# A change to a kernel

A Trainium2 kernel in raw Bass. Each change is traced through the code before it is run; then its result is given, and at the end why.

## The inputs

From the reference program:

~~~python
D_MODEL = 1024
BATCH = 1
SEQ = 512
DEPTH = 1
D_MIX = D_MODEL
GDN_HEADS = 4
GDN_DK = 128
GDN_DV = 128
GDN_CONV = 4
GDN_CHUNK = 64
NSA_HEADS = 8
NSA_KV = 2
NSA_DH = 64
CMP_BLOCK = 32
CMP_STRIDE = 16
CMP_HIDDEN = 128
SEL_BLOCK = 64
SEL_TOPK = 16
WINDOW = 512
SEL_QCHUNK = 32
WIN_QBLOCK = 128
ROPE_THETA = 500000.0
ROPE_DIM = NSA_DH // 4
D_FF = 2816
EPS = 1e-6
NEG = -1e30
BIG = 1e30
W_GDN_QKV = GDN_HEADS * (2 * GDN_DK + GDN_DV)
W_GDN_Z = GDN_HEADS * GDN_DV
W_GDN_A = GDN_HEADS
W_GDN_B = GDN_HEADS
W_NSA_Q = NSA_HEADS * NSA_DH
W_NSA_KV = 2 * NSA_KV * NSA_DH
W_NSA_GATE = 3 * NSA_HEADS
D_IN = W_GDN_QKV + W_GDN_Z + W_GDN_A + W_GDN_B + W_NSA_Q + 3 * W_NSA_KV + W_NSA_GATE
kernel_name = "hybrid_gdn_nsa_macaron_block"
_drawn_inputs = setup_inputs
def setup_inputs(seed: int = 0) -> dict:
    key = jax.random.key(seed)
    ks = jax.random.split(key, 24)
    f32 = jnp.float32
    def nrm(k, shape, scale):
        return jax.random.normal(k, shape, f32) * scale
    def gain(k, shape):
        return 1.0 + 0.02 * jax.random.normal(k, shape, f32)
    dt = jnp.exp(jax.random.uniform(ks[9], (DEPTH, GDN_HEADS), f32) * (jnp.log(0.1) - jnp.log(0.001)) + jnp.log(0.001))
    return {
        "x": jax.random.normal(ks[0], (BATCH, SEQ, D_MODEL), f32),
        "ffn1_norm": gain(ks[1], (DEPTH, D_MODEL)),
        "ffn1_w_gate": nrm(ks[2], (DEPTH, D_MODEL, D_FF), D_MODEL ** -0.5),
        "ffn1_w_up": nrm(ks[3], (DEPTH, D_MODEL, D_FF), D_MODEL ** -0.5),
        "ffn1_w_down": nrm(ks[4], (DEPTH, D_FF, D_MODEL), D_FF ** -0.5),
        "mix_norm": gain(ks[5], (DEPTH, D_MODEL)),
        "w_in": nrm(ks[6], (DEPTH, D_MODEL, D_IN), D_MODEL ** -0.5),
        "gdn_conv_w": nrm(ks[7], (DEPTH, GDN_CONV, W_GDN_QKV), GDN_CONV ** -0.5),
        "gdn_a_log": jnp.log(jax.random.uniform(ks[8], (DEPTH, GDN_HEADS), f32, 1.0, 16.0)),
        "gdn_dt_bias": dt + jnp.log(-jnp.expm1(-dt)),
        "gdn_out_norm": gain(ks[10], (DEPTH, GDN_DV)),
        "cmp_pe_k": nrm(ks[11], (DEPTH, CMP_BLOCK, NSA_DH), 0.1),
        "cmp_w1_k": nrm(ks[12], (DEPTH, CMP_BLOCK * NSA_DH, CMP_HIDDEN), (CMP_BLOCK * NSA_DH) ** -0.5),
        "cmp_w2_k": nrm(ks[13], (DEPTH, CMP_HIDDEN, NSA_DH), CMP_HIDDEN ** -0.5),
        "cmp_pe_v": nrm(ks[14], (DEPTH, CMP_BLOCK, NSA_DH), 0.1),
        "cmp_w1_v": nrm(ks[15], (DEPTH, CMP_BLOCK * NSA_DH, CMP_HIDDEN), (CMP_BLOCK * NSA_DH) ** -0.5),
        "cmp_w2_v": nrm(ks[16], (DEPTH, CMP_HIDDEN, NSA_DH), CMP_HIDDEN ** -0.5),
        "w_out": nrm(ks[17], (DEPTH, D_MIX, D_MODEL), D_MIX ** -0.5),
        "ffn2_norm": gain(ks[18], (DEPTH, D_MODEL)),
        "ffn2_w_gate": nrm(ks[19], (DEPTH, D_MODEL, D_FF), D_MODEL ** -0.5),
        "ffn2_w_up": nrm(ks[20], (DEPTH, D_MODEL, D_FF), D_MODEL ** -0.5),
        "ffn2_w_down": nrm(ks[21], (DEPTH, D_FF, D_MODEL), D_FF ** -0.5),
        "final_norm": gain(ks[22], (D_MODEL,)),
    }
def setup_inputs(seed=0):
    import zlib
    import numpy as np
    out = dict(_drawn_inputs(seed))
    spreads = {}
    factors = {'ffn1_norm': 5.504,
     'mix_norm': 3.997,
     'gdn_out_norm': 6.431,
     'cmp_pe_k': 8.0,
     'cmp_pe_v': 25.089,
     'ffn2_norm': 7.949,
     'final_norm': 7.972}
    for name, (base, spread) in spreads.items():
        noise = np.random.default_rng([zlib.crc32(name.encode()), seed]).standard_normal(out[name].shape)
        drawn = base * np.exp(spread * noise) if base else spread * noise
        out[name] = __import__('jax').numpy.asarray(drawn.astype(out[name].dtype))
    for name, factor in factors.items():
        out[name] = (out[name] * factor).astype(out[name].dtype)
    return out
~~~

## The kernel

This version passes the check below. Parts that the changes do not touch are left out, as marked.

~~~python
from collections import namedtuple
from contextlib import ExitStack
import concourse.bass as bass
from concourse import mybir
from concourse.alu_op_type import AluOpType as ALU
ACT = mybir.ActivationFunctionType
F32 = mybir.dt.float32
F32R = mybir.dt.float32r
BF16 = mybir.dt.bfloat16
AX_X = mybir.AxisListType.X
P = 128
SEQ = 512
D_MODEL = 1024
KT = D_MODEL // P
TT = SEQ // P
D_FF = 2816
FT = D_FF // P
HALVES = (12, 10)
EPS = 1e-6
NEG = -1e30
GDN_HEADS, GDN_DK, CONV_TAPS, CHUNK = 4, 128, 4, 64
NSA_HEADS, NSA_KV, NSA_DH = 8, 2, 64
HPG = NSA_HEADS // NSA_KV
CMP_BLOCK, CMP_STRIDE, CMP_HIDDEN = 32, 16, 128
N_CMP = (SEQ - CMP_BLOCK) // CMP_STRIDE + 1
CMP_PAD = 32
SEL_BLOCK, SEL_TOPK, WINDOW = 64, 16, 512
ROPE_THETA, ROPE_DIM = 500000.0, NSA_DH // 4
# ... lines 29 to 35 stand in the diff
def columns(widths):
    at, out = 0, {}
    for name, w in widths:
        out[name] = (at, at + w)
        at += w
    return out, at
CONST_AT, CONST_N = columns(CONST_WIDTHS)
COMPACT = ("neg_chunk", "levels")
KEPT_AT, KEPT_N = columns([c for c in CONST_WIDTHS if c[0] not in COMPACT])
KEPT_RUNS = [("ident", "ones"), ("tri", "chunk_ones"), ("neg_causal", "neg_causal"), ("cos", "cmp_neg")]
PARAM_AT, PARAM_N = columns(PARAM_WIDTHS)
RING = 2
SLOT = 16 * P
HALF = 8 * P
PARTS = (8, 8, 6)
PLAIN = 3
DOWN = KT // 2
FFN_STEPS = FT + DOWN * len(PARTS)
MIX0 = FFN_STEPS
FULL_STEPS = 7
HALF0 = MIX0 + FULL_STEPS
HALF_STEPS = 7
HALVES_N = 2 * HALF_STEPS
CMP0 = HALF0 + HALF_STEPS
CMP_STEPS = 4
OUT0 = CMP0 + CMP_STEPS
OUT_STEPS = 4
FFN2_0 = OUT0 + OUT_STEPS
# ... lines 64 to 85 left out
    for half, tiles in enumerate(HALVES):
# ... lines 87 to 111 left out
CONV_EVACS = 2 * (FULL_STEPS - 1)
# ... lines 113 to 156 left out
TILE_AT = {t: n for n, t in enumerate(sorted(TILE_LAST, key=TILE_LAST.get))}
# ... lines 158 to 160 left out
def schedule():
    out, r = [], 0
    for n in range(HALVES_N):
        for g in range(len(KGROUPS)):
# ... lines 165 to 172 left out
            if g == 1 and 5 <= n <= 10:
                out.append(("rope", n - 5))
# ... lines 175 to 200 left out
def build(nc, dram, out):
    with ExitStack() as ctx:
# ... lines 203 to 205 left out
        def sem(name):
            return ctx.enter_context(nc.semaphore(name))
# ... lines 208 to 237 left out
        v_tok = sb("v_tok", TT * 4 * NSA_DH)[:, :].rearrange("p (t n) -> p t n", t=TT)
# ... lines 239 to 256 left out
        s_cmp = right("s_cmp", 2 * TT * HPG * CMP_PAD)[:, :].rearrange(
            "p (g t h n) -> p g t h n", g=2, t=TT, n=CMP_PAD)
# ... lines 259 to 266 left out
        bdv = right("bdv", 2 * HPG * NSA_DH)[:, :].rearrange("p (g n) -> p g n", g=2)
# ... lines 268 to 294 left out
        fold = sb("fold", CMP_PAD)[:, :]
        small = sb("small", TT * 32)[:, :].rearrange("p (t n) -> p t n", t=TT)
        kc = sb("kc", CMP_PAD)
        hid_k = sb("hid_k", 2 * CMP_PAD)
# ... lines 299 to 319 left out
        banks = [ctx.enter_context(nc.psum_tensor(f"bank{i}", [P, SEQ], F32)) for i in range(8)]
        def const(name):
            a, b = KEPT_AT[name]
            return consts[:, a:b]
# ... lines 324 to 326 left out
        ident, tri, ones = const("ident"), const("tri"), const("ones")[:, 0:1]
# ... lines 328 to 353 left out
        step_done = sem("step_done")
# ... lines 355 to 376 left out
        last_added = sem("last_added")
        last_sq = sem("last_sq")
        last_summed = sem("last_summed")
        last_ss = sem("last_ss")
        last_rms = sem("last_rms")
        last_rstd = sem("last_rstd")
        last_bc = sem("last_bc")
        head_sq = sem("head_sq")
        head_sum = sem("head_sum")
        norms_landed = sem("norms_landed")
        half_landed = sem("half_landed")
        first_hi = sem("first_hi")
        first_lo = sem("first_lo")
        ss_ready = sem("ss_ready")
        rms_ready = sem("rms_ready")
        rstd_ready = sem("rstd_ready")
        bc_ready = sem("bc_ready")
        h_raw_ready = sem("h_raw_ready")
        h_ready = sem("h_ready")
        hp_hi_ready = sem("hp_hi_ready")
        r_ready = sem("r_ready")
        z_silu = sem("z_silu")
        y_ready = sem("y_ready")
        out_landed = sem("out_landed")
        small_evac = sem("small_evac")
        proj_evac = sem("proj_evac")
        conv_step = sem("conv_step")
# ... lines 404 to 410 stand in the diff
        pads_set = sem("pads_set")
        compact_ready = sem("compact_ready")
        turned_ready = sem("turned_ready")
        fold_ready = sem("fold_ready")
        w1_landed = sem("w1_landed")
        half_hi = sem("half_hi")
        half_lo = sem("half_lo")
        half_done = sem("half_done")
        cmp_in_ready = sem("cmp_in_ready")
        cmp_scaled = sem("cmp_scaled")
        cmp_done = sem("cmp_done")
        e_ready = sem("e_ready")
        hid_ready = sem("hid_ready")
        small_t = sem("small_t")
        small_f = sem("small_f")
        kcvc_mm = sem("kcvc_mm")
        kc_ready = sem("kc_ready")
        bdv_ready = sem("bdv_ready")
        tiny_act = sem("tiny_act")
        tiny_dve = sem("tiny_dve")
        cum_mm = sem("cum_mm")
        gcl_ready = sem("gcl_ready")
        cmp_mm = sem("cmp_mm")
        cmp_dve = sem("cmp_dve")
        cmp_exp = sem("cmp_exp")
        cmp_pt = sem("cmp_pt")
        cmp_pt_evac = sem("cmp_pt_evac")
# ... lines 438 to 501 left out
        def dve_head_sum(dve, c):
# ... lines 503 to 505 left out
            dve.tensor_tensor(sq, sq, SQ_HEAD[c], ALU.add).then_inc(head_sum, 1)
        def dve_head_fold(dve):
            dve.wait_ge(head_sum, 3)
            dve.tensor_tensor(sq_sum[:, :], sq[:, 0, :], sq[:, 1, :], ALU.add).then_inc(head_sum, 1)
# ... lines 510 to 527 left out
        def sum_up(pe, src, first, last):
            for t in range(TT):
                mm = pe.matmul(banks[6][:, t:t + 1], src[:, t * P:(t + 1) * P], ones,
# ... lines 531 to 582 left out
        def dve_hb_sum(dve, f, b):
# ... lines 584 to 586 left out
            in0, in1, op = {3: (B12, HB_RAW[1], ALU.subtract), 5: (HB_RAW[2], B12, ALU.subtract),
                            4: (HB_RAW[1], hb_sum[:, 5], ALU.add), 6: (HB_RAW[0], hb_sum[:, 4], ALU.subtract)}[b]
# ... lines 589 to 765 left out
        def pe_last_sum(pe, half):
# ... lines 767 to 769 left out
            for src, first in ((sq_sum, True), (sq[:, 1, :], False)):
                if not first:
                    pe.wait_ge(last_sq, 2 * half + 2)
                for i in range(2):
                    t = 2 * half + i
                    mm = pe.matmul(out[:, i:i + 1], src[:, t * P:(t + 1) * P], ones,
# ... lines 776 to 784 left out
        def dve_last(dve):
            st = FFN[1][-1]
            def add(half, ab):
                k, t = 2 * st.at + ab, tok_half(half)
                dve.wait_ge(last_part, 2 * half + ab + 1)
                dve.scalar_tensor_tensor(x[:, k, t], last_bank(ab, half), 0.5, x[:, k, t], ALU.mult, ALU.add)\
# ... lines 791 to 802 left out
            add(0, 0)
            add(0, 1)
            add(1, 0)
            root(0)
            add(1, 1)
# ... lines 808 to 832 left out
        def pool_last(pool):
            for half in range(2):
                t = tok_half(half)
                pool.wait_ge(last_sq, 2 * half + 1)
                pool.tensor_tensor(sq_sum[:, t], sq_sum[:, t], sq[:, 0, t], ALU.add).then_inc(last_summed, 1)
# ... lines 838 to 868 left out
        def pool_weight_sums(pool, st):
# ... lines 870 to 875 left out
            pool.tensor_tensor(S[0], A[3], A[2], ALU.add).then_inc(s_sum, 1)
# ... lines 877 to 883 left out
        def pool_first_sums(pool, st):
# ... lines 885 to 888 left out
            pool.tensor_tensor(S[1], A[3], A[2], ALU.add).then_inc(s_early, 1)
# ... lines 890 to 896 left out
            pool.tensor_tensor(S[0], A[3], A[2], ALU.add).then_inc(s_sum, 4)
# ... lines 898 to 975 left out
        def dve_post(dve, st, part):
# ... lines 977 to 980 left out
            if part == 0:
                dve.wait_ge(p1_copied, st.s + 1)
                dve_c_free(dve, st)
                dve.tensor_tensor(c_sb[:, 0:TOK], u1, b[0][:, TOK:SEQ], ALU.add).then_inc(post_done, 1)
                dve.wait_ge(prod_done, 3 * st.s + 2)
                dve.tensor_tensor(u2, u1, b[1][:, 0:TOK], ALU.add).then_inc(post_done, 1)
            elif part == 1:
                dve.wait_ge(prod_done, 3 * st.s + 3)
                dve.wait_ge(post_done, n5 + 2)
                dve.tensor_tensor(u43.rearrange("p (b t) -> p b t", b=2), b[2].rearrange("p (b t) -> p b t", b=2),
                                  per_head(u2, 2), ALU.add).then_inc(post_done, 1)
                dve.wait_ge(post_done, n5 + 3)
                dve.tensor_tensor(c_sb[:, 3 * TOK:], u43[:, TOK:], b[2][:, 0:TOK], ALU.add).then_inc(post_done, 1)
            else:
                dve.wait_ge(step_done, splits(st.step) + 1)
                dve.tensor_tensor(c_sb[:, TOK:3 * TOK], u43, b[3], ALU.add).then_inc(post_done, 1)
# ... lines 997 to 1002 left out
        def dve_ffn(dve, f):
            for before, st, then in after(f)[PLAIN:]:
# ... lines 1005 to 1023 left out
                if isinstance(st, Down) and st is not FFN[1][-1]:
                    for ab in range(2):
                        k = 2 * st.at + ab
                        dve.wait_ge(step_done, splits(st.step) + 1)
                        dve.scalar_tensor_tensor(x[:, k, :], banks[4 * (st.step % 2) + ab][:, :], 0.5, x[:, k, :],
                                                 ALU.mult, ALU.add).then_inc(x_added, 1)
# ... lines 1030 to 1039 left out
        def pool_sums(pool, m):
            pool_clear(pool, m)
            for k in range(KT - 2 if m == 3 else KT - 1):
# ... lines 1043 to 1045 left out
                pool.tensor_tensor(sq_sum[:, :], sq_sum[:, :], sq[:, k % 2, :], ALU.add).then_inc(sq_summed, 1)
# ... lines 1047 to 1098 left out
        def half_of(ap3, g):
            return ap3[g * NSA_DH:(g + 1) * NSA_DH]
# ... lines 1101 to 1103 left out
        def rope_source(r):
            if r < 2:
                return z[:, r, :], nk_rot[:, r, :]
            return nq[:, r - 2, :], nq_rot[:, r - 2, :]
        def w1_landed_after(piece):
            return w1_landed if piece % 2 else raw_landed[0], 16 * (piece // 2 + 1 + (0 if piece % 2 else CMP_LOADS0))
        def sp_cmp(sp, piece):
            cols = half_cols(piece)
            sp.dma_start(raw[:, 0, cols], dram["w1"][piece // 2, :, cols]).then_inc(w1_landed_after(piece)[0], 16)
        def sp_mixer(sp):
            for m in range(FULL_STEPS):
                step = MIX0 + m
                sp.wait_ge(lo_ready, step - 1)
                if FULL_KIND[m] == "small":
                    sp.dma_start(raw[:, m % 2, 0:KT * P], dram["w_small"]).then_inc(raw_landed[m % 2], 16)
                else:
                    sp.dma_start(raw[:, m % 2, :], dram["w_in"][FULL_TILE[m], :, :])\
                      .then_inc(raw_landed[m % 2], 16)
            for s in range(HALF_STEPS):
                par = HALF_LOAD[s][0]
                if s < 2:
                    sp.wait_ge(lo_ready, HALF0 + s - 1)
                elif s == 2:
                    sp.wait_ge(half_lo, 2)
                else:
                    sp.wait_ge(half_lo, 2 * s)
                sp.dma_start(raw[:, par, :], dram["w_in"][HALF_TILE[s], :, :]).then_inc(raw_landed[par], 16)
                for piece in {2: (0, 1), 3: (2, 3, 4), 4: (5, 6, 7)}.get(s, ()):
                    if piece == 0:
                        sp.wait_ge(half_lo, 4)
# ... lines 1134 to 1139 stand in the diff
                else:
                    sp.wait_ge(lo_ready, splits(OUT0 + o) - 1)
                here = raw[:, o % 2, :].rearrange("p (b k n) -> p b k n", b=2, k=KT)
                rows = dram["w_out"][o, :, :].rearrange("p (b k n) -> p b k n", b=2, k=KT)
                sp.dma_start(here[:, :, 0:4, :], rows[:, :, 0:4, :]).then_inc(raw_landed[o % 2], 16)
                for g in range(2):
                    for r in range(2):
                        for b in range(2):
                            sp.dma_start(half_of(here, g)[:, b, 4 + r:8:2, :],
                                         rows[r * NSA_DH:(r + 1) * NSA_DH, b, 4 + 2 * g:6 + 2 * g, :])\
                              .then_inc(wout_landed[o % 2], 16)
        def act_split(act, step, cols=SLOT):
            par = step % RING
            if step == MIX0 + 1:
                cols = KT * P
            act.wait_ge(raw_landed[par], 16 * (step // RING + 1))
            act.wait_ge(step_done, splits(step) - 1)
            act.activation(w_hi[:, par, 0:cols], raw[:, par, 0:cols], ACT.Copy).then_inc(hi_ready, 1)
        def dve_split(dve, step, cols=SLOT):
            par = step % RING
            if step == MIX0 + 1:
                cols = KT * P
            dve.wait_ge(hi_ready, splits(step) + 1)
            dve.tensor_tensor(w_lo[:, par, 0:cols], raw[:, par, 0:cols], w_hi[:, par, 0:cols].bitcast(F32),
                              ALU.subtract).then_inc(lo_ready, 1)
        def act_half_split(act, n):
            par, loads = HALF_LOAD[n // 2]
            act.wait_ge(raw_landed[par], 16 * loads)
# ... lines 1168 to 1179 left out
        def pe_projection(pe):
# ... lines 1181 to 1191 left out
            for m in range(1, FULL_STEPS):
                par = m % 2
                pe.wait_ge(lo_ready, MIX0 + m + 1)
                if m == 2 or m >= 4:
                    pe.wait_ge(proj_evac, 2 * conv_pair(m - 2) + 2)
# ... lines 1197 to 1202 left out
                if m == 2:
                    pe.wait_ge(small_f, 1)
                    for t in range(TT):
                        mm = pe.transpose(banks[5][:, 32 * t:32 * (t + 1)],
                                          small_feat[0:32, t * P:(t + 1) * P], ident[0:32, 0:32])
                    mm.then_inc(small_t, 1)
                if 1 <= m - 1 <= 4:
                    for ab in range(2):
                        t = 2 * (m - 2) + ab
                        pe.wait_ge(kqv_sq, t + 1)
                        for tt in range(TT):
                            col = 2 * P + 16 * (t // 4) + 4 * tt + t % 4
                            if t < GDN_HEADS:
                                mm = pe.matmul(banks[6][:, col:col + 1], sq[:, ab, tt * P:(tt + 1) * P], ones,
                                               start=True, stop=True)
                                continue
                            for c in range(2):
                                tok = slice(tt * P + c * CHUNK, tt * P + (c + 1) * CHUNK)
                                mm = pe.matmul(banks[6][other_half(c), col:col + 1], sq[:, ab, tok], ones,
                                               start=True, stop=True)
                        mm.then_inc(l2_done, 1)
        def pe_half(pe, n, g):
            if g == 0:
                pe.wait_ge(half_lo, n + 1)
                if n == 0:
                    pe.wait_ge(proj_evac, CONV_EVACS - 2)
                if n in (2, 3):
                    pe.wait_ge(v_evac, n - 1)
                elif n in (4, 5):
# ... lines 1232 to 1239 stand in the diff
                    if n == 0 and (t, k) == (0, 0):
                        pe.wait_ge(proj_evac, CONV_EVACS)
                    tok, w = slice(t * P, (t + 1) * P), slice((4 * n + k) * 2 * P, (4 * n + k + 1) * 2 * P)
                    mm = three_pass(pe, banks[t][:, 0:2 * P], h_hi[:, 4 * n + k, tok], h_lo[:, 4 * n + k, tok],
                                    w_hi[:, 1, w], w_lo[:, 1, w], n == 0 and k == 0, n == 1 and k == 3)
                if b == KT:
                    mm.then_inc(half_done, 1)
                return
            for k in range(a, b):
                mm = three_pass(pe, banks[n % 2][:, :], *slot_w(1, (n % 2) * KT + k), h_hi[:, k, :], h_lo[:, k, :],
                                k == 0, k == KT - 1)
            if b == KT:
                mm.then_inc(half_done, 1)
        def act_half_end(act, n):
            kind, ab = HALF_KIND[n // 2], n % 2
            if kind == "v":
                if n == 1:
                    act.wait_ge(half_done, 2)
                    for t in range(TT):
                        act.activation(v_tok[:, t, :], banks[t][:, 0:2 * P], ACT.Copy, scale=rstd[:, t:t + 1])\
                           .then_inc(v_evac, 1)
            if n + 2 < HALVES_N:
                act_half_split(act, n + 2)
            if kind == "z":
                act.wait_ge(proj_evac, CONV_EVACS + n - 3)
                act.activation(z[:, n - 10, :], z[:, n - 10, :], ACT.Silu).then_inc(z_silu, 1)
        def dve_half_end(dve, n):
            kind, ab = HALF_KIND[n // 2], n % 2
            if kind != "v":
                dve.wait_ge(half_done, n + 1)
            if kind == "cmp":
                dve.wait_ge(kqv_ready, 12)
                pos = param("pe_k" if ab == 0 else "pe_v")
                dve.tensor_tensor(cmp_in[ab][:, 0, :], banks[ab][:, :], r_sb, ALU.mult).then_inc(cmp_scaled, 1)
                dve.wait_ge(cmp_scaled, n - 1)
                for r in (1, 0):
                    i = slice(r * CMP_STRIDE, (r + 1) * CMP_STRIDE)
                    if r == 0:
                        dve.wait_ge(cmp_in_ready, 2 * (n - 2) + 1)
                    dve.tensor_tensor(cmp_in[ab][:, r, :].rearrange("p (n i) -> p n i", i=CMP_STRIDE),
                                      cmp_in[ab][:, 0, :].rearrange("p (n i) -> p n i", i=CMP_STRIDE),
                                      pos[:, i].unsqueeze(1).to_broadcast([P, SEQ // CMP_STRIDE, CMP_STRIDE]),
                                      ALU.add).then_inc(cmp_in_ready, 1)
            elif kind == "rope_k":
                dve.tensor_tensor(z[:, ab, :], banks[ab][:, :], r_sb, ALU.mult).then_inc(proj_evac, 1)
            elif kind == "rope_q":
                dve.scalar_tensor_tensor(nq[:, n - 6, :], banks[ab][:, :], NSA_DH ** -0.5, r_sb, ALU.mult, ALU.mult)\
                   .then_inc(proj_evac, 1)
            elif kind == "z":
                dve.wait_ge(rope_ready, 2 if n < HALVES_N - 2 else 6)
# ... lines 1290 to 1312 stand in the diff
                    act.wait_ge(small_t, 1)
                    act.activation(small, banks[5][:, 0:P].rearrange("p (t n) -> p t n", t=TT),
                                   ACT.Copy).then_inc(small_evac, 1)
                if m + 2 < FULL_STEPS:
                    act_split(act, MIX0 + m + 2)
                elif m == FULL_STEPS - 2:
                    act_half_split(act, 0)
                    act_half_split(act, 1)
                if FULL_KIND[m] == "conv":
                    for ab in range(2):
                        t = 2 * conv_pair(m) + ab
                        act.wait_ge(conv_step, CONV_TAPS * (t + 1))
                        act.activation(kqv[:, t, :], cv[:, ab, :], ACT.Silu).then_inc(kqv_ready, 1)
                        if t < 2 * GDN_HEADS:
                            act.wait_ge(kqv_ready, t + 1)
                            if t >= 2:
                                act.wait_ge(l2_done, t - 1)
                            act.activation(sq[:, ab, :], kqv[:, t, :], ACT.Square).then_inc(kqv_sq, 1)
                if m == 5:
                    act_scalars(act)
        def dve_projection(dve):
            for m in range(FULL_STEPS):
                if FULL_KIND[m] == "conv":
                    dve.wait_ge(step_done, MIX0 + m + 1)
                    if m == 0:
                        dve.wait_ge(r_ready, 2)
                        dve.wait_ge(params_landed, 16)
                        dve.wait_ge(pads_set, 4)
                    for ab in range(2):
# ... lines 1342 to 1344 left out
                        dve.tensor_tensor(pre[:, ab, CONV_TAPS - 1:PRE], banks[2 * ab + m % 2][:, :], r_sb, ALU.mult)\
                           .then_inc(proj_evac, 1)
# ... lines 1347 to 1353 left out
                if FULL_KIND[m] == "small":
# ... lines 1355 to 1362 left out
                    for c in range(FOLDS):
                        rows = slice(c * CMP_PAD, (c + 1) * CMP_PAD)
                        dve.tensor_copy(fold[rows], ident[rows, rows]).then_inc(fold_ready, 1)
                if m == 2:
                    dve.wait_ge(small_evac, 1)
                    dve.tensor_tensor(tiny["apd"][:, :].rearrange("p (t h) -> p t h", t=TT), small[:, :, 0:4],
                                      per_head(param("dt_bias"), TT), ALU.add).then_inc(tiny_dve, 1)
                if FULL_KIND[m] == "conv":
                    for ab in range(2):
                        t = 2 * conv_pair(m) + ab
                        if t == CONV_EVACS - 1:
                            dve_chunk_sums(dve)
                        dve.wait_ge(proj_evac, t + 1)
                        if t >= 2:
                            dve.wait_ge(kqv_ready, t - 1)
                        for j in range(CONV_TAPS):
# ... lines 1379 to 1382 left out
                            else:
                                dve.wait_ge(conv_step, CONV_TAPS * t + j)
                                c = dve.scalar_tensor_tensor(cv[:, ab, :], tap, w, cv[:, ab, :],
                                                             ALU.mult, ALU.add)
# ... lines 1387 to 1408 left out
        def dve_scalars(dve):
# ... lines 1410 to 1414 left out
            dve.tensor_tensor(tiny["a_max"][:, :], tiny["a_max"][:, :], tiny["a_ln"][:, :], ALU.add)\
# ... lines 1416 to 1421 left out
            dve.tensor_scalar(sg_exp, sg_exp, 1.0, None, ALU.add).then_inc(tiny_dve, 1)
# ... lines 1423 to 1446 left out
        def pe_scalars(pe):
            pe.wait_ge(tiny_dve, 5)
            pe.matmul(banks[6][:, 288:304], tri, tiny["g"][:, :], start=True, stop=True)
            pe.matmul(banks[6][:, 304:320], const("chunk_ones"), tiny["g"][:, :], start=True, stop=True)\
              .then_inc(cum_mm, 1)
            for c in range(2):
                inside = const("chunk_ones")[:, c * CHUNK:c * CHUNK + 1]
# ... lines 1454 to 1459 left out
        def pe_cmp(pe, piece):
            c, part = piece // 2, piece % 2
            kv, par = c // 2, c % 2
            pe.wait_ge(*w1_landed_after(piece))
            if piece == 0:
# ... lines 1465 to 1467 left out
                for g in range(2):
                    pe.matmul(banks[2 + g][0:FOLDS * CMP_PAD, 0:2 * P], zero_bf[:, 0:FOLDS * CMP_PAD],
                              ident_bf[:, :].unsqueeze(1).to_broadcast([P, 2, P]), start=True, stop=False)
            for i in range(part * CMP_STRIDE // 2, (part + 1) * CMP_STRIDE // 2):
                for g in range(2):
                    taps = half_of(cmp_in[kv], g)[:, par, :].rearrange("p (n i) -> p i n", i=CMP_STRIDE)
                    rows = slice(CMP_PAD * (i % FOLDS), CMP_PAD * (i % FOLDS) + N_CMP)
                    mm = pe.matmul(banks[2 + g][rows, kv * P:(kv + 1) * P], taps[:, i, par:par + N_CMP],
                                   half_of(raw[:, 0, i * P:(i + 1) * P], g),
                                   start=False, stop=(piece == 2 * CMP_STEPS - 1 and i >= CMP_STRIDE - FOLDS))
            mm.then_inc(cmp_done, 1)
        def act_hid_parts(act):
            act.wait_ge(cmp_done, 2 * CMP_STEPS)
            for g in range(2):
                act.activation(hid_parts[0:FOLDS * CMP_PAD, g, :], banks[2 + g][0:FOLDS * CMP_PAD, 0:2 * P], ACT.Copy).then_inc(hid_parts_ready, 1)
        def pe_hid(pe):
            pe.wait_ge(hid_parts_ready, 2)
            pe.wait_ge(fold_ready, FOLDS)
            for kv in range(2):
                for g in range(2):
                    at = CMP_PAD * (2 * kv + g)
                    mm = pe.matmul(banks[3][:, 2 * P + at:2 * P + at + CMP_PAD], hid_parts[0:FOLDS * CMP_PAD, g, kv * P:(kv + 1) * P],
                                   fold[0:FOLDS * CMP_PAD], start=True, stop=True)
# ... lines 1491 to 1498 left out
        def pe_scores(pe, h):
            pe.wait_ge(kc_ready, 2)
            pe.wait_ge(bdv_ready, 8)
            pe.wait_ge(proj_evac, CONV_EVACS + 3 + h)
            for t in range(TT):
                for g in range(2):
                    o = (t * HPG + h) * CMP_PAD
                    mm = pe.matmul(banks[2 + g][:, o:o + CMP_PAD],
# ... lines 1507 to 1519 left out
        def pe_scalars(pe):
            pe.wait_ge(tiny_dve, 5)
            pe.matmul(banks[6][:, 288:304], tri, tiny["g"][:, :], start=True, stop=True)
            pe.matmul(banks[6][:, 304:320], const("chunk_ones"), tiny["g"][:, :], start=True, stop=True)\
              .then_inc(cum_mm, 1)
            for c in range(2):
                inside = const("chunk_ones")[:, c * CHUNK:c * CHUNK + 1]
# ... lines 1527 to 1532 left out
        def act_hid(act):
            act.wait_ge(hid_mm, 1)
            act.wait_ge(pads_set, 4)
            for g in range(2):
                act.activation(hid_k[:, g * CMP_PAD:g * CMP_PAD + N_CMP],
                               banks[3][:, 2 * P + CMP_PAD * g:2 * P + CMP_PAD * g + N_CMP], ACT.Silu)\
                   .then_inc(hid_ready, 1)
            for g in range(2):
                at = 2 * P + CMP_PAD * (2 + g)
                act.activation(hid_v[:, g, :].rearrange("p (h n) -> p h n", h=HPG)[:, :, 0:N_CMP],
                               per_head(banks[3][:, at:at + N_CMP], HPG), ACT.Silu).then_inc(hid_ready, 1)
        def dve_kcvc(dve):
            dve.wait_ge(kcvc_mm, 1)
            for g in range(2):
                rows = slice(g * NSA_DH, (g + 1) * NSA_DH)
                dve.tensor_copy(kc[rows, :], banks[2][rows, 64 + g * CMP_PAD:64 + (g + 1) * CMP_PAD])\
                   .then_inc(kc_ready, 1)
            for g in range(2):
                for h in range(HPG):
                    rows = slice(h * CMP_PAD, (h + 1) * CMP_PAD)
                    dve.tensor_copy(bdv[rows, g, h * NSA_DH:(h + 1) * NSA_DH],
                                    banks[2][rows, 128 + 64 * g:192 + 64 * g]).then_inc(bdv_ready, 1)
        def dve_scores(dve):
            dve.wait_ge(cmp_mm, TT)
            neg = const("cmp_neg").rearrange("p (t n) -> p t n", t=TT).unsqueeze(2)\
                .to_broadcast([P, TT, HPG, CMP_PAD])
            for g in range(2):
                bank = banks[2 + g][:, :].rearrange("p (t h n) -> p t h n", t=TT, h=HPG)
                dve.tensor_tensor(s_cmp[:, g], bank, neg, ALU.add).then_inc(cmp_dve, 1)
# ... lines 1562 to 1564 left out
        def dve_cmp_softmax(dve, i):
            valid = const("cmp_valid").rearrange("p (t n) -> p t n", t=TT).unsqueeze(2)\
                .to_broadcast([P, TT, HPG, CMP_PAD])
# ... lines 1568 to 1572 left out
            elif i == 2:
                dve.wait_ge(cmp_dve, 3)
                dve.tensor_tensor(flat, flat, over(cmp_max[:, :], CMP_PAD), ALU.subtract).then_inc(cmp_dve, 1)
            elif i == 3:
# ... lines 1577 to 1580 left out
                dve.tensor_reduce(cmp_sum[:, :], flat, AX_X, ALU.add).then_inc(cmp_dve, 1)
# ... lines 1582 to 1591 left out
            else:
                dve.wait_ge(cmp_dve, 11)
                dve.tensor_tensor(flat, flat, over(cmp_f[:, :], CMP_PAD), ALU.mult).then_inc(cmp_dve, 1)
# ... lines 1595 to 1604 left out
        def pe_attention(pe, i):
            if i == 0:
                pe.wait_ge(rope_ready, 6)
                pe.wait_ge(consts_bf, 3)
                pe.wait_ge(proj_evac, CONV_EVACS + 10)
# ... lines 1610 to 1643 left out
            if PV_LAG <= i < NPAIR + PV_LAG:
# ... lines 1645 to 1651 left out
                for kt in range(t + 1):
                    for g in range(2):
                        mm = pe.matmul(o_bank(t)[g * NSA_DH:(g + 1) * NSA_DH, j * P:(j + 1) * P],
                                       v_tok[:, kt, (2 * br + g) * NSA_DH:(2 * br + g + 1) * NSA_DH],
# ... lines 1656 to 1667 left out
        def pe_tile_start(pe, t):
            pe.matmul(o_bank(t)[:, :], zero_bf[:, :], per_head(ident_bf[:, :]), start=True, stop=False)
            for j in range(HPG):
                for g in range(2):
                    pe.matmul(o_bank(t)[g * NSA_DH:(g + 1) * NSA_DH, j * P:(j + 1) * P],
                              bdv[:, g, j * NSA_DH:(j + 1) * NSA_DH], p_cmp_t[:, 2 * t + g, :],
                              start=False, stop=False)
        def act_out_piece(act, piece):
            par, c = OUT0 % RING, slice(piece * SEQ, (piece + 1) * SEQ)
            if piece == 0:
# ... lines 1678 to 1681 left out
            act.activation(w_hi[:, par, c], raw[:, par, c], ACT.Copy).then_inc(hi_ready if piece == 3 else piece_hi, 1)
        def dve_out_piece(dve, piece):
            par, c = OUT0 % RING, slice(piece * SEQ, (piece + 1) * SEQ)
            dve.wait_ge(*((hi_ready, splits(OUT0) + 1) if piece == 3 else (piece_hi, piece + 1)))
            dve.tensor_tensor(w_lo[:, par, c], raw[:, par, c], w_hi[:, par, c].bitcast(F32),
                              ALU.subtract).then_inc(lo_ready if piece == 3 else piece_lo, 1)
# ... lines 1688 to 1863 left out
        def pe_gdn_tile(pe, tt, name):
# ... lines 1865 to 1879 left out
            for which, count in waits.get(name, []):
# ... lines 1881 to 1945 left out
        def dve_gdn_pair(dve, p, name):
            b = h8(gbank(p, name))
            l = level_of(name)
            if name == "g_arg":
                dve.wait_ge(neg_g_ready, p + 1)
                dve.tensor_tensor(C["decay"], b, C["decay"], ALU.add).then_inc(darg_ready, 1)
# ... lines 1952 to 1968 left out
        def dve_gdn_tile(dve, tt, name):
# ... lines 1970 to 1981 left out
            elif name == "o":
                dve.wait_ge(oq_ready, GDN_HEADS * (tt + 1))
                here = slice(tt * P, (tt + 1) * P)
                dve.tensor_tensor(kqv[:, 8:12, here], T4["oq"][s], b, ALU.add).then_inc(o_ready, 1)
            else:
                dve.wait_ge(sdec_ready, 2 * tt + int(name[1]) + 1)
                dve.tensor_tensor(state, state_dec, b, ALU.add).then_inc(state_ready, 1)
# ... lines 1989 to 2069 left out
                if o == 0:
                    act.wait_ge(pt_done, 2 * NPAIR)
                if o + 1 < OUT_STEPS:
                    act.wait_ge(wout_landed[(o + 1) % 2], 128 * ((o + 1) // 2 + 1))
                if o + 1 < OUT_STEPS:
                    act_split(act, OUT0 + o + 1)
                else:
                    act_split_ffn(act, FFN[1][0])
                for ab in range(2):
                    act_square(act, 2, 2 * o + ab)
                    act_hp(act, 2, 2 * o + ab)
        def dve_out(dve):
            for o in range(OUT_STEPS):
                if o + 1 < OUT_STEPS:
                    dve_split(dve, OUT0 + o + 1)
                else:
                    dve_split_ffn(dve, FFN[1][0])
                dve.wait_ge(step_done, splits(OUT0 + o) + 1)
                for ab in range(2):
                    k = 2 * o + ab
                    dve.tensor_tensor(x[:, k, :], x[:, k, :], out_bank(o % 2, ab), ALU.add)\
                       .then_inc(x_added, 1)
                for ab in range(2):
                    dve_hp(dve, 2, 2 * o + ab)
        def pe_mixer(pe):
            pe_projection(pe)
            for what, *n in SCHEDULE:
                if what == "half":
# ... lines 2098 to 2105 stand in the diff
                    pe_hid(pe)
                elif what == "kcvc":
                    pe_kcvc(pe)
                elif what == "scores":
                    pe_scores(pe, *n)
                elif what == "cmp_pt":
                    pe_cmp_pt(pe, *n)
                elif what == "att":
                    pe_attention(pe, *n)
                elif what == "gdn":
                    for tt, name in ROUNDS[n[0]]:
                        pe_gdn(pe, tt, name)
            pe_out(pe)
        def act_mixer(act):
            act_split(act, MIX0 + 1)
            act.wait_ge(rest_landed, 48)
            act_rms(act, 1)
            act_r(act, 1)
            act_projection(act)
            act_scalars_end(act)
            act_gdn(act, 0, "g_arg")
            act.activation(ident_bf[:, :], ident, ACT.Copy).then_inc(consts_bf, 1)
            act.activation(neg_causal_bf[:, :], const("neg_causal"), ACT.Copy).then_inc(consts_bf, 1)
            act.activation(zero_bf[:, :], ident, ACT.Copy, scale=0.0).then_inc(consts_bf, 1)
            for what, *n in SCHEDULE:
                if what == "half_end":
                    act_half_end(act, *n)
                elif what == "hid_sum":
                    act_hid_parts(act)
                    act_hid(act)
                elif what == "softmax" and n[0] == 2:
                    act_cmp_exp(act)
                elif what == "cmp_pt":
                    act_cmp_pt(act, *n)
                elif what == "gdn_rms":
                    act_gdn_rms(act)
                elif what == "att":
                    act_attention(act, *n)
                elif what == "gdn":
# ... lines 2145 to 2149 left out
        def dve_mixer(dve):
# ... lines 2151 to 2153 left out
            dve_gdn(dve, 0, "g_arg")
            for what, *n in SCHEDULE:
                if what == "scalars":
                    dve_scalars_end(dve)
                elif what == "half_end":
                    dve_half_end(dve, *n)
                elif what == "rope":
                    dve_rope(dve, *n)
                elif what == "kcvc":
                    dve_kcvc(dve)
                elif what == "softmax":
                    dve_cmp_softmax(dve, *n)
                elif what == "att":
                    dve_attention(dve, *n)
                elif what == "gdn_rms":
                    dve_gdn_rms(dve)
                elif what == "gdn_fin":
                    dve_gdn_fin(dve)
                elif what == "gdn":
                    for tt, name in ROUNDS[n[0]]:
                        if (tt, name) != (0, "g_arg"):
                            dve_gdn(dve, tt, name)
            dve_out(dve)
            dve_ffn_start(dve, 1)
        def pool_mixer(pool):
            pool.wait_ge(step_done, MIX0)
            pool.memset(pre[:, :, 0:CONV_TAPS - 1], 0.0).then_inc(pads_set, 1)
            pool.memset(hid_k[:, :], 0.0).then_inc(pads_set, 1)
# ... lines 2182 to 2187 stand in the diff
                elif what == "gdn":
                    for tt, name in ROUNDS[n[0]]:
                        pool_gdn(pool, tt, name)
        block = ctx.enter_context(nc.Block())
        @block.sync
        def _(sp):
            sp_ffn(sp, 0)
            sp_mixer(sp)
            sp_ffn(sp, 1)
            for half in range(2):
                t = tok_half(half)
                for k in range(KT):
                    sp.wait_ge(y_ready, half * KT + k + 1)
                    sp.dma_start(out[:, k, t], x[:, k, t]).then_inc(out_landed, 16)
            sp.wait_ge(out_landed, 32 * KT)
        @block.gpsimd
        def _(pool):
            pool.memset(eps_col, EPS).then_inc(eps_set, 1)
            pool_ffn(pool, 0)
            pool_sums(pool, 1)
            pool_mixer(pool)
            pool_sums(pool, 2)
            pool_ffn(pool, 1)
            pool_sums(pool, 3)
            pool_last(pool)
        @block.scalar
        def _(act):
            first = CONST_AT["ones"][1]
# ... lines 2216 to 2251 left out
            dve_hp(dve, 0, 6)
            dve_hp(dve, 0, 7)
            dve_head_sum(dve, 2)
            dve_head_sum(dve, 3)
            dve_head_fold(dve)
            dve_split_ffn(dve, FFN[0][1])
            dve_ffn_start(dve, 0)
            dve_ffn(dve, 0)
            dve_mixer(dve)
            dve_ffn(dve, 1)
            dve_last(dve)
        @block.tensor
        def _(pe):
            pe_ffn(pe, 0)
            pe_mixer(pe)
            pe_ffn(pe, 1)
def shape_constants(np):
    i, j = np.arange(P)[None, :], np.arange(P)[:, None]
    same = (i // CHUNK) == (j // CHUNK)
    c = {"ident": np.eye(P), "tri": same & (j <= i), "chunk_ones": same,
         "neg_chunk": np.where(same & (j <= i), 0.0, NEG), "neg_causal": np.where(i <= j, 0.0, NEG)}
    levels = []
    for l in range(6):
        b = 1 << l
        levels.append((i // (2 * b) == j // (2 * b)) & (i // b % 2 == 1) & (j // b % 2 == 0))
    c["levels"] = np.concatenate(levels, 1)
    half = ROPE_DIM // 2
# ... lines 2279 to 2292 stand in the diff
    c["cmp_valid"] = valid.reshape(P, -1)
    c["cmp_neg"] = np.where(valid, 0.0, NEG).reshape(P, -1)
    c["ones"] = np.ones((P, 2))
    return np.concatenate([np.asarray(c[k], np.float32) for k, _ in CONST_WIDTHS], 1)
def lay_out(inp, np):
    a = {k: np.asarray(v) for k, v in inp.items()}
    out = {"x": a["x"][0].T.reshape(KT, P, SEQ).transpose(1, 0, 2), "consts": shape_constants(np)}
    def col(v):
        return v.reshape(-1, P).T
    def twice(m):
        return np.concatenate([m, m], 0)
    w2_k = a["cmp_w2_k"][0]
    out["params"] = np.concatenate([
        col(a["ffn1_norm"][0]), col(a["mix_norm"][0]), col(a["ffn2_norm"][0]), col(a["final_norm"]),
        a["gdn_conv_w"][0][:, CONV_ORDER].reshape(CONV_TAPS, 12, P).transpose(2, 1, 0).reshape(P, -1),
        a["gdn_out_norm"][0][:, None], np.repeat(a["gdn_a_log"], P, 0), np.repeat(a["gdn_dt_bias"], P, 0),
        twice(a["cmp_pe_k"][0].T), twice(a["cmp_pe_v"][0].T), np.concatenate([w2_k, w2_k], 1),
        a["cmp_w2_v"][0]], 1)
    for f, name in enumerate(("ffn1", "ffn2")):
        gu = np.stack([a[name + "_w_gate"][0], a[name + "_w_up"][0]])
        out["gate_up%d" % f] = gu.reshape(2, KT, P, FT, P).transpose(3, 2, 0, 1, 4).reshape(FT, P, SLOT)
        row = 0
        for half, tiles in enumerate(HALVES):
            d = a[name + "_w_down"][0][row:row + tiles * P]
            out["down%d%d" % (f, half)] = d.reshape(tiles, P, KT, P).transpose(2, 1, 0, 3).reshape(KT, P, tiles * P)
            row += tiles * P
    w_in = a["w_in"][0]
# ... lines 2320 to 2322 left out
    out["w_in"] = np.concatenate([w[:10], v, w[10:]], 0)
    w_small = np.zeros((D_MODEL, P), w_in.dtype)
    w_small[:, :32] = w_in[:, SMALL_COLS]
    out["w_small"] = w_small.reshape(KT, P, P).transpose(1, 0, 2).reshape(P, KT * P)
    w1 = np.stack([a["cmp_w1_k"][0], a["cmp_w1_v"][0]]).reshape(2, 2, 16, NSA_DH, CMP_HIDDEN)
    w1 = w1.transpose(0, 1, 3, 2, 4).reshape(CMP_STEPS, NSA_DH, SLOT)
    out["w1"] = np.concatenate([w1, w1], 1)
    out["w_out"] = a["w_out"][0].reshape(KT, P, 4, 2, P).transpose(2, 1, 3, 0, 4).reshape(4, P, SLOT)
    return out
def column_orders():
# ... lines 2333 to 2336 left out
    kvw = 2 * NSA_KV * NSA_DH
    kvc, kvs, kvw0 = nq0 + NSA_HEADS * NSA_DH, nq0 + NSA_HEADS * NSA_DH + kvw, nq0 + NSA_HEADS * NSA_DH + 2 * kvw
# ... lines 2339 to 2343 left out
    for j in range(HPG):
        for h in (j, HPG + j):
            cols += list(range(nq0 + h * NSA_DH, nq0 + (h + 1) * NSA_DH))
# ... lines 2347 to 2351 left out
def kernel(**inputs):
    import numpy as np
    import concourse.bacc as bacc
    from concourse.bass_utils import run_bass_kernel_spmd
    arrays = {k: np.ascontiguousarray(v) for k, v in lay_out(inputs, np).items()}
# ... lines 2357 to 2363 left out
    return np.ascontiguousarray(y.transpose(1, 0, 2).reshape(D_MODEL, SEQ).T)[None]
~~~

## The check

Each version is built for the chip and then run in the instruction-level simulator with its race detector on. The run must end, and the outputs must be finite and agree with the reference within bounds. A version can fail by a data race, a semaphore race, a deadlock, NaN or inf, wrong values, a read of memory that it has not written, or a refusal by the build. The simulator fills memory that was never written with NaN and refuses most reads of bytes that still belong to an earlier tile.

## Change 1, to the kernel above

~~~diff
--- before.py
+++ after.py
@@ -29,7 +29,7 @@
 assert SEQ // SEL_BLOCK <= SEL_TOPK and WINDOW >= SEQ
 assert sum(HALVES) == FT and N_CMP < CMP_PAD
 CONST_WIDTHS = [("ident", P), ("ones", 2), ("tri", P), ("chunk_ones", P), ("neg_chunk", P), ("neg_causal", P),
-                ("levels", 6 * P), ("cos", SEQ), ("sin", SEQ), ("rope_swap", P), ("cmp_valid", TT * CMP_PAD),
+                ("levels", 6 * P), ("cos", SEQ), ("sin", SEQ), ("cmp_valid", TT * CMP_PAD),
                 ("cmp_neg", TT * CMP_PAD)]
 PARAM_WIDTHS = [("norms", 4 * KT), ("conv_w", 12 * CONV_TAPS), ("out_norm", 1), ("a_log", 4), ("dt_bias", 4),
                 ("pe_k", CMP_BLOCK), ("pe_v", CMP_BLOCK), ("w2_k", P), ("w2_v", NSA_DH)]
@@ -404,7 +404,8 @@
         kqv_ready = sem("kqv_ready")
         kqv_sq = sem("kqv_sq")
         l2_done = sem("l2_done")
-        rope_mm = sem("rope_mm")
+        rope_swapped = [sem("rope_swapped_%d" % i) for i in range(2)]
+        rope_cleared = sem("rope_cleared")
         rope_a = sem("rope_a")
         rope_b = sem("rope_b")
         rope_ready = sem("rope_ready")
@@ -1134,6 +1135,10 @@
                     elif piece >= 2:
                         sp.wait_ge(cmp_done, piece - 1)
                     sp_cmp(sp, piece)
+                    if piece == 2:
+                        sp_rope(sp, 0)
+                for r in {3: (1,), 4: (2, 3), 5: (4, 5)}.get(s, ()):
+                    sp_rope(sp, r)
             for o in range(OUT_STEPS):
                 if o < RING:
                     sp.wait_ge(cmp_done, 2 * CMP_STEPS) if o == 0 else sp.wait_ge(half_lo, HALVES_N)
@@ -1232,8 +1237,6 @@
                     pe.wait_ge(cmp_in_ready, 2 * (n - 3))
                 elif n >= 6:
                     pe.wait_ge(proj_evac, CONV_EVACS + n - 5)
-                if 6 <= n <= 11:
-                    pe.wait_ge(rope_b, n - 5)
             a, b = KGROUPS[g]
             if n < 2:
                 for t, k in V_ORDER[2 * a:2 * b]:
@@ -1290,23 +1293,27 @@
                 dve.tensor_tensor(z[:, n - 10, :], banks[ab][:, :], r_sb, ALU.mult).then_inc(proj_evac, 1)
             if n + 2 < HALVES_N:
                 dve_half_split(dve, n + 2)
-        def rope_bank(r):
-            return banks[r % 2]
-        def pe_rope(pe, r):
-            pe.wait_ge(proj_evac, CONV_EVACS + r + 1)
-            pe.matmul(rope_bank(r)[:, :], const("rope_swap"), rope_source(r)[0],
-                      start=True, stop=True).then_inc(rope_mm, 1)
+        def sp_rope(sp, r):
+            src, swapped = rope_source(r)[0], z[:, 2 + r % 2, :]
+            sp.wait_ge(proj_evac, CONV_EVACS + r + 1)
+            if r < 2:
+                sp.wait_ge(rope_cleared, r + 1)
+            else:
+                sp.wait_ge(rope_ready, r - 1)
+            for g in range(2):
+                a, b, c = [g * NSA_DH + i * ROPE_DIM // 2 for i in range(3)]
+                sp.dma_start(swapped[a:b], src[b:c]).then_inc(rope_swapped[r % 2], 16)
+                sp.dma_start(swapped[b:c], src[a:b]).then_inc(rope_swapped[r % 2], 16)
         def dve_rope(dve, r):
             src, dst = rope_source(r)
             dve.wait_ge(proj_evac, CONV_EVACS + r + 1)
             dve.tensor_tensor(dst, src, const("cos"), ALU.mult).then_inc(rope_a, 1)
-            dve.wait_ge(rope_mm, r + 1)
-            if r >= 2:
-                dve.wait_ge(rope_ready, r - 1)
-            dve.tensor_tensor(z[:, 2 + r % 2, :], rope_bank(r)[:, :], const("sin"), ALU.mult).then_inc(rope_b, 1)
+            swapped = z[:, 2 + r % 2, :]
+            dve.wait_ge(rope_swapped[r % 2], 64 * (r // 2 + 1))
+            dve.tensor_tensor(swapped, swapped, const("sin"), ALU.mult).then_inc(rope_b, 1)
             dve.wait_ge(rope_a, r + 1)
             dve.wait_ge(rope_b, r + 1)
-            dve.tensor_tensor(dst, dst, z[:, 2 + r % 2, :], ALU.add).then_inc(rope_ready, 1)
+            dve.tensor_tensor(dst, dst, swapped, ALU.add).then_inc(rope_ready, 1)
         def act_projection(act):
             for m in range(FULL_STEPS):
                 if m == 2:
@@ -2098,8 +2105,6 @@
                     pe_half(pe, *n)
                 elif what == "scalars":
                     pe_scalars(pe)
-                elif what == "rope":
-                    pe_rope(pe, *n)
                 elif what == "cmp":
                     pe_cmp(pe, *n)
                 elif what == "hid_sum":
@@ -2182,6 +2187,9 @@
             pool.memset(hid_v, 0.0).then_inc(pads_set, 1)
             pool.memset(bdv, 0.0).then_inc(pads_set, 1)
             pool.memset(state, 0.0).then_inc(state_ready, 1)
+            pool.memset(z[:, 2, :], 0.0).then_inc(rope_cleared, 1)
+            pool.wait_ge(small_t, 1)
+            pool.memset(z[:, 3, :], 0.0).then_inc(rope_cleared, 1)
             for what, *n in SCHEDULE:
                 if what == "att":
                     pool_scale(pool, *n)
@@ -2279,14 +2287,11 @@
     inv = np.float32(ROPE_THETA) ** (-np.arange(half, dtype=np.float32) / np.float32(half))
     ang = np.arange(SEQ, dtype=np.float32)[None, :] * inv[:, None]
     cos, sin = np.ones((P, SEQ), np.float32), np.zeros((P, SEQ), np.float32)
-    swap = np.zeros((P, P), np.float32)
     for g in (0, NSA_DH):
         for r in range(half):
             cos[g + r], cos[g + half + r] = np.cos(ang[r]), np.cos(ang[r])
-            sin[g + r], sin[g + half + r] = np.sin(ang[r]), np.sin(ang[r])
-            swap[g + half + r, g + r] = -1.0
-            swap[g + r, g + half + r] = 1.0
-    c["cos"], c["sin"], c["rope_swap"] = cos, sin, swap
+            sin[g + r], sin[g + half + r] = -np.sin(ang[r]), np.sin(ang[r])
+    c["cos"], c["sin"] = cos, sin
     pos = np.arange(P)[:, None, None] + P * np.arange(TT)[None, :, None]
     n = np.arange(CMP_PAD)[None, None, :]
     valid = (n < N_CMP) & (n * CMP_STRIDE + CMP_BLOCK - 1 <= pos)
~~~

### Trace

1. The diff in order.
 - `CONST_WIDTHS`: `rope_swap` (P columns) leaves the constants.
 - Semaphores: `rope_mm` goes; `rope_swapped[0..1]` and `rope_cleared` arrive.
 - `sp_mixer`: `sp_rope(0)` after piece 2, then ropes 1 and (2,3) after the pieces of s = 3 and 4, and ropes (4,5) after the load for s = 5.
 - `pe_half`: `pe.wait_ge(rope_b, n - 5)` for n = 6..11 goes.
 - `rope_bank` and `pe_rope` go; `sp_rope` copies rows of `z` or `nq` into `z[:, 2 + r % 2, :]`.
 - `dve_rope`: multiplies that buffer in place by `sin`.
 - `pe_mixer`: the rope branch goes.
 - `pool_mixer`: clears `z[:, 2]`, waits `small_t`, clears `z[:, 3]`.
 - `shape_constants`: the sign moves from `swap` into `sin`.

2. Constants. `KEPT_RUNS` names its runs by end columns, and the last, `("cos", "cmp_neg")`, keeps both ends; `shape_constants` concatenates by `CONST_WIDTHS`. The printed uses of `rope_swap` all leave together. The table shrinks by 128 columns. Closed.

3. Arithmetic. `ROPE_DIM // 2` is 8. For g = 0 the list is a, b, c = 0, 8, 16; for g = 1 it is 64, 72, 80. Row r receives row r + 8, and row r + 8 receives row r. Formerly out[g+r] was −x[g+8+r], times +sin. Now it is x[g+8+r] times −sin. The second half is x[g+r] times +sin in both. On the other rows `sin` is 0, so the buffer must only be finite there; the memset supplies 0, and each in-place product leaves 0. The result is the same.

4. Who writes the buffer before the first read? For r = 0, `sp.wait_ge(rope_cleared, r + 1)` waits for the clear of `z[:, 2]`; for r = 1, count 2 waits for both. Could the second memset supply count 1? Pool waits `small_t` only between them and its queue is FIFO, and each Q7 core finishes its share of the first before its share of the second, so count 1 means the first. DVE reads `z[:, 2 + r % 2]` after `rope_swapped`, which follows the clear through SP.

5. Legality. The copies are SBUF to SBUF from SP, partitions only in dim 0, 8 partitions each. The DMA page of the Trainium skill lets any plain copy go out on SP, but a cast only from GpSimd. Do the dtypes agree? Source and destination for r < 2 are both `z`; the allocation of `nq` is left out, though the removed fp32 matmul read `nq` beside an fp32 `rope_swap`. No conflict shows. DVE operands are full-partition and start in one quadrant. The DMAs never touch PSUM.

6. Semaphore counts. Each rope posts four DMAs, 64 per rope. r = 0: `rope_swapped[0]` must reach 64; r = 2: 128; r = 4: 192. Could a later rope's copies fill an earlier wait? The same skill page warns that DMAs sharing a semaphore can fill a count before an earlier one has landed. Rope 2 starts only at `rope_ready` 1, which DVE posts after its wait for 64. Rope 4 needs 3, after 128. Within one rope only the full total is awaited, so all four have landed.

7. Reuse of the buffer. Rope 2 writes `z[:, 2]` after `rope_ready` ≥ 1, that is after the add of rope 0 read it. Rope 5 waits for 4, after rope 3. The z projections for n = 12 and 13 write `z[:, 2]` and `z[:, 3]` under `rope_ready` 6. Those for n = 10 and 11 write `z[:, 0:2]` under 2, after the copies out of them were awaited by DVE. Sources are read by SP after `proj_evac` CONV_EVACS + r + 1, the increment of the half with n = 4 + r. Ordered.

8. The removed PE wait. It kept half n off a bank that the rope product had filled and DVE read. No rope product is in PSUM now. For n = 6, `proj_evac` CONV_EVACS + 1 still orders half 6 after the evacuation of bank 0 by half 4; for n = 11, the count CONV_EVACS + 6 covers half 9. Closed.

9. The clears against earlier tenants. Pool clears after `step_done` MIX0, beside the memset of `pre`. `z[:, 3]` waits for `small_t`, the transposes reading `small_feat`, which suggests that `small_feat` shares that space. The allocations are left out, so nothing shown contradicts `z[:, 2]` being free. The added Pool wait cannot hold the chain: `state`, `bdv` and the pads are set before it, and PE reaches the transposes at m = 2 without needing later Pool work.

10. Can SP's in-order queue deadlock? Rope 0 needs half 4 evacuated, then pieces 3 and 4 follow. DVE meets rope 0 at n = 5, g = 1. SP needs `half_lo` 6 (posted in `dve_half_end(3)`) and `cmp_done` 1 for piece 2. Does PE have to reach piece 3 before half 4 ends? `schedule` is partly left out, so the place of each `cmp` is not printed.

11. Rope 1 stands after piece 4, which needs `cmp_done` 3, so PE's piece 2. The load for s = 4 (halves 8, 9) already followed piece 4, so piece 2 precedes half 8 on PE. Half 7 waits for half 5's evacuation and `half_lo` 8, which both come before DVE's rope 1. So rope 1 is reached. Its own `proj_evac` count, half 5, follows rope 0 on DVE. Closed.

12. Rope 2 stands after piece 7, which needs `cmp_done` 6, so PE's piece 5. DVE meets rope 2 at n = 7, before the end of half 7; half 9 on PE waits `proj_evac` for half 7. So piece 5 must precede half 9. The old load order shows only that it precedes half 10. If it sat between, the queues would close a cycle; the deciding lines are left out. Ropes 3 to 5: s = 5 needs `half_lo` 10, posted at the end of half 7, after rope 2; ropes 4 and 5 follow halves 8 and 9. Rope 3 needs half 7 evacuated and `rope_ready` 2, neither of which needs a later SP load.

13. Weighing. Values, counts, reuse and bank hazards all close. The riskiest new access is the copy into `z[:, 2 + r % 2, :]`, closed by `rope_cleared` and `sp.wait_ge(rope_ready, r - 1)`. What remains is the possible SP stall at rope 2, which no printed line makes certain; the placement of rope 0 ahead of pieces 3 and 4 fits a schedule that was consulted. The forecast is a pass, with a hang as the main alternative.

Verdict before the run: it passes the check (chance of passing: 72 in 100).

### Result

The version passed the check.

## Why change 1 passed

A near version failed with a data race:

~~~text
RaceCondition: Single-core race (core 0)
WRITE(z) without proper synchronization with prior op WRITE(z) which is Pool instruction #98, but this WRITE is only synchronized with Pool instructions through #96.
Prior Instruction I-586 :  PL Memset out=[dt.float32@z_set+1024:[[2048, 128], [1, 1024]]] mode=Const constant=0  update:S[rope_cleared]++1
Current Instruction I-2888 : DVE TensorTensor wait:S[step_done]>=36 out=[dt.float32@z_set+1536:[[2048, 32], [1, 512]]] in=[dt.float32@bank4_set:[[512, 32], [1, 512]], dt.float32@r_sb_set:[[512, 32], [1, 512]]] op=AluOpType.mult  update:S[small_f]++1
~~~

From that version to this one:

~~~diff
--- before.py
+++ after.py
@@ -1298,5 +1298,5 @@
             sp.wait_ge(proj_evac, CONV_EVACS + r + 1)
             if r < 2:
-                sp.wait_ge(rope_cleared, 1)
+                sp.wait_ge(rope_cleared, r + 1)
             else:
                 sp.wait_ge(rope_ready, r - 1)
@@ -2188,5 +2188,7 @@
             pool.memset(bdv, 0.0).then_inc(pads_set, 1)
             pool.memset(state, 0.0).then_inc(state_ready, 1)
-            pool.memset(z[:, 2:4, :], 0.0).then_inc(rope_cleared, 1)
+            pool.memset(z[:, 2, :], 0.0).then_inc(rope_cleared, 1)
+            pool.wait_ge(small_t, 1)
+            pool.memset(z[:, 3, :], 0.0).then_inc(rope_cleared, 1)
             for what, *n in SCHEDULE:
                 if what == "att":
~~~

The place most easily broken is the clear of the new swap buffers. In the projection phase `z[:, 3, :]` holds `small_feat`: the near version's message shows DVE writing 32 partitions of `z` from element 1536 of each 2,048-element row (512 elements, the whole of `z[:, 3, :]`), from `bank4`, with an increment of `small_f`. Pool's single memset of `z[:, 2:4, :]` (1,024 elements from element 1024, as printed) covered those bytes, and nothing ordered the two writes; DVE was synchronized with Pool only through #96, while the memset was #98.

This version clears `z[:, 2, :]` alone at that point, then `pool.wait_ge(small_t, 1)`, then `z[:, 3, :]`. PE posts `small_t` on the last transpose that reads `small_feat`, after `pe.wait_ge(small_f, 1)`, so the second clear follows both the DVE write and the PE reads. SP's `sp.wait_ge(rope_cleared, r + 1)` makes rope 1 wait for that later clear; rope 0 needs only the first.

The rule is from the message and the code: two writes to the same bytes by different engines need a chain of waits between them. The later stages hold by `rope_swapped` at 64, 128, 192 and by `rope_ready` r − 1. What either version does on a chip: not run.

The trace in hindsight. The forecast was right. Step 9 decided it: it took `small_t` as the guard for `small_feat` in `z[:, 3]`. That was inferred, since the allocations are left out; the message now confirms the overlap. Step 4 supplies the matching `rope_cleared` counts. Step 12 rested on the left-out part of `schedule` and left a possible SP stall at rope 2; the run ended, so that doubt is settled for the simulator. Step 5 left the dtype of `nq` unseen, and the build accepted it.

To carry over. When a change clears or reuses a buffer earlier than its old first write, find every name that aliases those bytes at that time, and check that the clear waits for the alias's last reader.
